# A change to a kernel

A Trainium2 kernel in raw Bass. Each change is traced through the code before it is run; then its result is given, and at the end why.

## The inputs

From the reference program:

~~~python
D_MODEL = 1024
BATCH = 1
SEQ = 128
DEPTH = 2
DEC_BATCH = 1
DEC_SEQ = 512
PAST_LEN = 128
GRID_W = 64
N_BRANCH = 3
BR_W = 512
HY_W = 512
HY_ORDER = 2
HY_SHORT = 3
HY_BANDS = 16
HY_POS_DIM = 1 + 2 * HY_BANDS
HY_FFN = 64
DA_HEADS = 4
DA_HEAD_DIM = 64
DA_V_DIM = 2 * DA_HEAD_DIM
MLA_HEADS = 8
MLA_NOPE = 64
MLA_ROPE = 32
MLA_V = 64
MLA_Q_LORA = 384
MLA_KV_LORA = 256
ROPE_BASE = 10000.0
Q_BLOCK = 128
ALPHA = (2 * DEPTH) ** 0.25
BETA = (8 * DEPTH) ** -0.25
LN_EPS = 1e-5
RMS_EPS = 1e-6
IN_SIZES = (3 * HY_W,
            2 * DA_HEADS * DA_HEAD_DIM,
            2 * DA_HEADS * DA_HEAD_DIM,
            DA_HEADS * DA_V_DIM,
            MLA_Q_LORA,
            MLA_KV_LORA,
            MLA_ROPE,
            N_BRANCH * BR_W,
            N_BRANCH * D_MODEL)
IN_SPLITS = tuple(int(v) for v in np.cumsum(IN_SIZES)[:-1])
D_IN = int(sum(IN_SIZES))
kernel_name = 'hybrid_hyena_diffattn_mla_dit_step'
~~~

The reference program's inputs, by name, type and shape:

~~~text
x_prompt: float32 [1, 128, 1024]
x_sample: float32 [1, 512, 1024]
c: float32 [1, 1024]
cache_diff_k: float32 [1, 2, 128, 2, 4, 64]
cache_diff_v: float32 [1, 2, 128, 4, 128]
cache_mla_ckv: float32 [1, 2, 128, 256]
cache_mla_krope: float32 [1, 2, 128, 32]
c_ctx: float32 [1024]
w_mod: float32 [2, 1024, 3072]
b_mod: float32 [2, 3072]
w_in: float32 [2, 1024, 8352]
hy_conv_w: float32 [2, 3, 1536]
hy_conv_b: float32 [2, 1536]
hy_ffn_w1: float32 [2, 33, 64]
hy_ffn_b1: float32 [2, 64]
hy_ffn_w2: float32 [2, 64, 64]
hy_ffn_b2: float32 [2, 64]
hy_ffn_w3: float32 [2, 64, 2048]
hy_sin_freq: float32 [2, 2, 64]
hy_log_decay: float32 [2, 2048]
hy_skip: float32 [2, 2, 512]
da_lambda: float32 [2, 4, 64]
da_subln: float32 [2, 128]
mla_q_norm: float32 [2, 384]
mla_w_uq: float32 [2, 384, 768]
mla_kv_norm: float32 [2, 256]
mla_w_ukv: float32 [2, 256, 1024]
w_branch: float32 [2, 3, 512, 1024]
w_out: float32 [2, 1024, 1024]
ln_g: float32 [2, 1024]
ln_b: float32 [2, 1024]
~~~

## The kernel

This version passes the check below. Parts that the changes do not touch are left out, as marked.

~~~python
import math
from contextlib import ExitStack
import numpy as np
import concourse.bass as bass
from concourse import mybir
DEPTH, D, LAT, CTX, PAST = 2, 1024, 512, 128, 128
NTOK = LAT + CTX
HALF = NTOK // 2
KD = D // 128
NT = NTOK // 128
HY, HY_FFN, POS = 512, 64, 33
CT = HY // 128
GRID_W = 64
DAH, DHD, DAV = 4, 64, 128
MH, MN, MR, MV = 8, 64, 32, 64
QL, KVL = 384, 256
NKEY = PAST + NTOK
LKEY = PAST + LAT
ALPHA = (2 * DEPTH) ** 0.25
LN_EPS, RMS_EPS = 1e-5, 1e-6
DA_SCALE = DHD ** -0.5
MLA_SCALE = (MN + MR) ** -0.5
T_HY, T_Q, T_K, T_V, T_DQ, T_DKV, T_KR, T_PATH, T_MERGE = 0, 12, 16, 20, 24, 27, 29, 30, 42
C_KR = 3 * HY + 3 * 512 + QL + KVL
C_PATH = C_KR + MR
D_IN = C_PATH + 3 * 512 + 3 * D
TWO_PI = 2 * math.pi
MAGIC = 1.5 * 2 ** 23
PI_HI, PI_MID = 6.28125, 0.0019350051879882812
PI_LO = TWO_PI - PI_HI - PI_MID
SLOTS = 4
VECS = [("ln_g", KD), ("ln_b", KD), ("hy_conv_w", 36), ("hy_conv_b", 12), ("hy_skip", 8), ("hy_ffn", 4), ("da_subln", 1),
        ("mla_q_norm", 3), ("mla_kv_norm", 2)]
NVEC = sum(n for _, n in VECS)
def vec(vecs, name):
    at = [n for n, _ in VECS].index(name)
    start = sum(n for _, n in VECS[:at])
    return vecs[:, start:start + VECS[at][1]]
LAG = 2
def attention_steps(tag, heads, fillers, before=None, behind=None, full=False):
# ... lines 41 to 57 left out
def path_steps(n):
    return [("path", CT * n + c) for c in range(CT)]
def merge_steps(n):
    return [(kind, KD * n + d) for d in range(KD) for kind in ("mgate", "mbranch")]
MOD_PATH, MOD_MERGE, MOD_OUT = ((0, 1, 1, 1), (0, 0, 1, 1)), ((2, 1, 2, 1, 2, 1, 2, 1), (1,) * 6 + (0, 0)), ((0, 1, 2, 1, 2, 1, 2, 0), (0,) * 8)
MODS = [[("gmod", g) for g in range(KD)] + [("nmod", g) for g in range(2 * KD if l < DEPTH - 1 else 0)] for l in range(DEPTH)]
EARLY = [sum(MOD_PATH[l]) + sum(MOD_MERGE[l]) for l in range(DEPTH)]
assert all(EARLY[l] + sum(MOD_OUT[l]) == len(MODS[l]) for l in range(DEPTH))
def mod_buffer(l, m):
    return 0 if l else m % 3 if m < EARLY[0] else 3 + (m - EARLY[0]) % 5
def mod_user(l, m):
    users = [(a, n) for a in range(DEPTH) for n in range(len(MODS[a])) if mod_buffer(a, n) == mod_buffer(l, m)]
    return users.index((l, m)), users
class ModSteps:
    def __init__(self, l):
        self.l, self.done, self.loaded = l, 0, 0
    def loads(self):
        steps = []
        while self.loaded < EARLY[self.l]:
            at, users = mod_user(self.l, self.loaded)
            if at and users[at - 1][0] == self.l and users[at - 1][1] >= self.done:
                break
            steps.append(("mload", self.loaded))
            self.loaded += 1
        return steps
    def take(self, n):
        self.done += n
        return MODS[self.l][self.done - n:self.done]
def start_steps(ahead, inside):
    s = [("ht", c) for c in range(4)] + ahead + [("two", 0)]
    for c in range(4, KD):
        s += [("ht", c), ("two", c - 3)] + inside.get(c - 3, [])
    return s + [("two", kk) for kk in range(5, KD)]
def layer_steps(l):
    if l == 0:
        p = [("pmod", g) for g in range(4)]
        f = [("ffn", 0), ("ffn", 1)] + [("filt", t) for t in range(NT)] + [("fdft", i) for i in range(5)]
        rows = [("pmrow", g) for g in range(4)]
        s = [("lam", 0)] + f[:1] + rows[:1] + f[1:2] + rows[1:2] + p[:1] + rows[2:3] + p[1:2] + f[2:4] + rows[3:] + p[2:3]
        s += f[4:5] + p[3:] + start_steps([], {2: f[5:6], 4: f[6:7]})
        s += [("conv", 0), ("conv", 1), ("fdft", 0), ("fdft", 1), ("conv", 2), ("fdft", 2), ("conv", 3), ("fdft", 3), ("fdft", 4)]
    else:
        f = [("filt", t) for t in range(NT)]
        s = [("lam", 0)] + start_steps([], {2: f[:1], 4: f[1:2]})
        s += f[2:3] + [("conv", 0), ("conv", 1)] + f[3:4] + [("conv", 2)] + f[4:] + [("conv", 3)]
        s += [("fdft", i) for i in range(5)]
    for o in range(2):
        convs = [("conv", 4 + 4 * o + c) for c in range(4)]
        if o:
            f = [("filt", NT + t) for t in range(NT)]
            s += f[:1] + convs[1:2] + f[1:3] + convs[2:3] + f[3:] + convs[3:]
            s += [("fdft", 5 + i) for i in range(5)]
        s += [("zt", 3 * o + i) for i in range(3)]
        s += [("zdft", 5 * o + i) for i in range(5)]
        s += path_steps(0) + [("qk", 0)] if o else convs + [("conv", 8)]
        s += [("inv", 4 * o + c) for c in range(4)] + [("turn", 0) if o else ("taps", 8)]
    s += [("qk", c) for c in range(1, 8)]
    for c in range(4):
        s += [("v", c)] + ([("kc", 0), ("sk", 0)] if c == 0 else [])
        if c:
            s += [("vt", c - 1)]
    s += [("vt", 3)]
    s += attention_steps("da", DAH, merge_steps(0), behind=lambda h: [("dasq", h), ("dams", h)], full=True)
    s += [("dasq", 3), ("dqkv", 0), ("dams", 3), ("dqkv", 1), ("dart", 0), ("dqkv", 2)] + [("dab", h) for h in range(DAH)]
    s += [("dqkv", 3), ("mms", 0), ("dqkv", 4), ("kr", 0), ("mms", 1)]
    p = path_steps(1)
    s += p[:1] + [("mrt", 0)] + p[1:3] + [("mb", 0), ("mb", 1)] + p[3:] + [("cc", 0), ("sc", 0)]
    s += [("mv", i) for i in range(3)]
    def head(h, t):
        now = [("mqr", h // 4)] if t == 0 and h % 4 == 0 else []
        if t == 2 and h % 2 == 0:
            now.append(("mqn", h // 2))
        if t == 3:
            now.append(("mqh", h))
        return now + ([("mk", h // 2)] if t == NT - 1 and h % 2 == 0 else [])
    s += [step for t in range(NT) for step in head(0, t)] + attention_steps("ml", MH, merge_steps(1), head)
    mods = ModSteps(l)
    for c, step in enumerate(path_steps(2)):
        s += [step] + ([("cload", 0)] if c == 0 else []) + mods.loads() + mods.take(MOD_PATH[l][c])
    for d in range(KD):
        gate, branch = merge_steps(2)[2 * d:2 * d + 2]
        s += [gate] + mods.loads() + [branch] + mods.take(MOD_MERGE[l][d])
    for d in range(KD):
        s += [("wo", d)]
        if d:
            s += [("xt", d - 1)]
        s += mods.take(MOD_OUT[l][d])
        if l < DEPTH - 1:
            s += {3: [("nffn", 0)], 4: [("nsin", 0)], 5: [("nffn", 1)], 6: [("nsin", 1)]}.get(d, [])
    return s + [("xt", KD - 1), ("ln", 0)]
STEPS = [layer_steps(l) for l in range(DEPTH)]
def owned(kind, i):
    first = {"conv": T_HY, "path": T_PATH, "mgate": T_MERGE, "qk": T_Q, "v": T_V, "dqkv": T_DQ, "kr": T_KR}
    if kind in first:
        return [("in", first[kind] + i)]
    if kind == "mbranch":
        return [("br", i)]
    return [("out", i)] if kind == "wo" else []
STREAM = [(l, kind, i, key) for l in range(DEPTH) for kind, i in STEPS[l] for key in owned(kind, i)]
TILE_AT = {}
for g_, (l_, kind_, i_, _) in enumerate(STREAM):
    TILE_AT.setdefault((l_, kind_, i_), g_)
NW = 3
NP = 5
SPLIT = [(kind, i) for kind, i in STEPS[0] if owned(kind, i)]
NSPLIT = len(SPLIT)
SPLIT_AT = {step: n for n, step in enumerate(SPLIT)}
def spectrum_user(n, j):
    o, z = divmod(n, 2)
    at = 6 * o + 3 * z
    if z:
        return (("ctx_spec", n + 1), ("spec_ready", at + 1), ("odd_ready", 3 * o + 2), ("spec_ready", at + 2), ("odd_ready", 3 * o + 3))[j]
    return (("spec_ready", at + 1), ("odd_ready", 3 * o + 1), ("spec_ready", at + 2), ("spec_ready", at + 3), ("ctx_spec", n + 1))[j]
JOBS = {
# ... lines 172 to 225 left out
PER = dict(row_ready=4, px_ready=4, ln_scaled=5, ss_ready=2 * KD, g_ready=KD + 1, h_f32=4, h_act=4, h_hi=8, h_lo=8, br_f32=12, br_hi=12, mg_hi=8, mg_ready=8,
# ... lines 227 to 253 left out
SLOT = slot_table()
# ... lines 255 to 267 left out
UPTO = upto_table()
LOW_DVE = [[SPLIT_AT["conv", 4 + c] for c in range(5)], [SPLIT_AT["path", c] for c in range(4)] + [SPLIT_AT["qk", c] for c in range(2)]]
LOW_BETWEEN = {("inv", 2): SPLIT_AT["conv", 9], ("conv", 9): SPLIT_AT["conv", 10], ("conv", 10): SPLIT_AT["conv", 11]}
LOWS = LOW_DVE[0] + list(LOW_BETWEEN.values()) + LOW_DVE[1]
def low_by_vector(l, n):
    return n in LOWS or (l == 0 and n in (0, 1))
def constants():
    f = np.float32
    pos_row = np.repeat(np.arange(LAT // GRID_W), GRID_W).astype(f)
    pos_col = np.tile(np.arange(GRID_W), LAT // GRID_W).astype(f)
    def rope(dim, reps):
        q = dim // 4
        freqs = (1.0 / (np.float32(10000.0) ** (np.arange(q, dtype=f) / q))).astype(f)
        cos, sin = [], []
        for pos in (pos_row, pos_col):
            ang = (pos[None, :] * freqs[:, None]).astype(f)
            cos += [np.cos(ang), np.cos(ang)]
            sin += [-np.sin(ang), np.sin(ang)]
        one = np.stack([np.concatenate(cos), np.concatenate(sin)], 1).astype(f)
        return np.tile(one, (reps, 1, 1))
    def feats(n):
        t = np.arange(n, dtype=f)
        ang = (f(TWO_PI / n) * t[:, None] * np.arange(1, 17, dtype=f)).astype(f)
        lin = t / f(n - 1)
        return np.concatenate([lin[:, None], np.cos(ang), -np.sin(ang)], -1).T.astype(f), lin
# ... lines 293 to 296 left out
    negt = np.stack([-lin_lat[t] for t in tok] + [-lin_ctx], 1).astype(f)
# ... lines 298 to 306 left out
    lam = np.stack([[0.8 - 0.6 * math.exp(-0.3 * l), 0.2 + 0.6 * math.exp(-0.3 * l)] for l in range(DEPTH)])
# ... lines 308 to 313 left out
def build(nc, A, O):
    f32, f32r = mybir.dt.float32, mybir.dt.float32r
    ALU = mybir.AluOpType
    ACT = mybir.ActivationFunctionType
    AX = mybir.AxisListType.X
    o_prompt, o_sample, o_k, o_v, o_ckv, o_kr = O
    x_mid = nc.dram_tensor("x_mid", (128, NT * D), f32, kind="Internal").ap()
    c_silus = nc.dram_tensor("c_silus", (2, D), f32, kind="Internal").ap()
    ctx = ExitStack()
    with ctx:
        at = [(nc.sbuf_base + 31) // 32 * 32]
        def sb(name, shape, dtype=f32, over=None):
            if over is None:
                over = at[0]
                at[0] += -(-int(np.prod(shape[1:])) * 4 // 32) * 32
                assert at[0] <= nc.sbuf_usable_end, name
            return nc.alloc_sbuf_tensor_at(name, shape, dtype, offset=over)
        Hh_at = at[0]
        Hh = sb("Hh", [128, KD, NTOK], f32r)
        Hl = sb("Hl", [128, KD, NTOK], f32r)
        pmod_w = sb("pmod_w", [128, NP, 2, KD, 128], over=Hh_at)
        late_w = sb("late_modulation_w", [128, 5, D], over=Hh_at + 4 * 5120)
        W = sb("W", [128, NW, KD, 128])
        Wh = sb("Wh", [128, 2, KD, 128], f32r)
        Wl_at = at[0]
        Wl = sb("Wl", [128, 2, KD, 128], f32r)
        cpad = sb("cpad", [128, KD, 32], over=Wl_at)
        MG = sb("MG", [128, KD * NTOK])
        br_at = at[0]
        BRh = sb("BRh", [128, CT, NTOK], f32r)
        BRl = sb("BRl", [128, CT, NTOK], f32r)
        BR = sb("BR", [128, 2 * CT * NTOK], over=br_at)
        raw = sb("raw", [128, 2, 644])
        th = sb("th", [128, 2, NTOK])
        fixed = sb("fixed", [128, 330])
        ident, ones = fixed[:, 0:128], fixed[:, 128:256]
        rope_m = sb("rope_m", [128, 2, LAT])
        negt, hmask = fixed[:, 256:261], fixed[:, 261:266]
# ... lines 352 to 375 left out
        WORK = 20640
        work = sb("work", [128, WORK])
        def area(base, off, *dims):
            n = int(np.prod(dims))
            ap = base[:, off:off + n]
            if len(dims) == 1:
                return ap
            names = "abcd"[:len(dims)]
            return ap.rearrange(f"p ({' '.join(names)}) -> p {' '.join(names)}",
                                **{c: d for c, d in zip(names, dims)})
        pmrow = area(work, 12816, 4, 128)
        ln_gc, ln_bc = vec(vecs, "ln_g"), vec(vecs, "ln_b")
        ZP = LAT + 2
        V4 = area(work, 0, CT, 642)
        G4 = area(work, 2568, CT, 642)
        feats = area(work, 5136, NTOK)[0:POS]
        rr = area(work, 5776, 2, NTOK)
        zT = area(work, 5136, NT, HY)
        tB, tC = area(work, 5136, 1024), area(work, 6160, 1024)
        PM = area(work, 7696, 2, 2, 1024)
# ... lines 396 to 399 left out
        HS = area(work, 12816, 2, 2, 1024)
        HSc = area(work, 16912, 2, HY)
        decay = area(work, 17936, 2, HY)
# ... lines 403 to 406 left out
        expld = area(BR, 2048, 2, 2, HY)
# ... lines 408 to 415 left out
        V = area(work, 5632, 6, 512)
        E = [area(work, off, 2, NTOK) for off in (8704, 8704 + 2 * NTOK, 17664)]
        PT = area(work, 11264, NT, LAT)
        PTc = area(work, 13824, 2, 128)
        OT = area(work, 14080, 4, NTOK)
# ... lines 421 to 426 left out
        Y = area(work, 0, 4, NTOK)
# ... lines 428 to 448 left out
        X = area(work, 0, NT, D)
# ... lines 450 to 458 left out
        PS = [ctx.enter_context(nc.psum_tensor(f"PS{i}", [128, 1024], f32)) for i in range(SLOTS)]
        sems = {}
        def sem(name):
            sems[name] = ctx.enter_context(nc.semaphore(name))
            return sems[name]
# ... lines 464 to 477 left out
        filter_here = sem("filter_weights_and_decays_here")
# ... lines 479 to 493 left out
        def after(name, l, count):
            return sems[name], l * PER[name] + count
        def mod_done(l, m):
            kind, i = MODS[l][m]
            return after("g_ready", l, i + 1) if kind == "gmod" else after("ss_ready", l + 1, i + 1)
        def filled(l, kind, i, j=0):
            s, u, _ = SLOT[l, kind, i, j]
            return full[s], u + 1
        def full_of(l, kind, i, j=0):
            return full[SLOT[l, kind, i, j][0]]
        def freed(l, kind, i, j=0):
            before = SLOT[l, kind, i, j][2]
            return (sems[before[0]], before[1]) if before else (consts_here, 16 * N_CONSTS)
        def tile_done(l, n):
            l, n = (l, n) if n >= 0 else (l - 1, n + NSPLIT)
            return filled(l, "two", 0, n) if n < 2 else filled(l, *SPLIT[n])
        def slot(l, kind, i, j=0):
            return PS[SLOT[l, kind, i, j][0]]
        def halves(ap):
            return ap.rearrange("p (a b) -> p a b", a=2)
        def two(ps, n=HALF, p=128):
            return ps[0:p, :].rearrange("p (a b) -> p a b", a=2)[:, :, 0:n]
        block = ctx.enter_context(nc.Block())
        N_CONSTS, N_SMALL, N_FILTER, N_DA, N_ML = 2, 2, 2, 3, 4
        @block.sync
        def _(sp):
            def weight(g):
                l, step, i, (kind, n) = STREAM[g]
                if g >= NW:
                    lb, sb_, ib, (kb, _) = STREAM[g - NW]
                    sp.wait_ge(*after("w_lo", lb, SPLIT_AT[sb_, ib] + 1))
                src = A[{"in": "w_in", "br": "w_branch", "out": "w_out"}[kind]][l, n]
                sp.dma_start(W[:, g % NW, 0:src.shape[1], :], src).then_inc(w_here[g % NW], 16)
            def first_modulation(g):
                if g >= NP:
                    sp.wait_ge(*filled(0, "pmrow", (g - NP) // 2))
                sp.dma_start(pmod_w[:, g % NP], A["w_mod"][0, 2 * g:2 * g + 2].rearrange("m p k n -> p m k n"))\
                  .then_inc(pmod_here[g % NP], 16)
            sp.dma_start(fixed[:], A["fixed"]).then_inc(consts_here, 16)
            sp.dma_start(crow, A["c_rows"]).then_inc(consts_here, 16)
            def load_x(l):
                if l == 0:
                    sp.dma_start(X[:, 0:4, :], A["x_sample"][0].rearrange("(t p) d -> p t d", p=128))\
                      .then_inc(x_here, 16)
                    sp.dma_start(X[:, 4, :], A["x_prompt"][0]).then_inc(x_here, 16)
                else:
                    sp.dma_start(X, x_mid.rearrange("p (t d) -> p t d", t=NT)).then_inc(x_here, 32)
            PART, HERE = (0, 1, 1, 2, 2, 3, 3), (feats_here, filter_here, forward_here, inverse_here)
            def layer_tables(l, part):
                if part == 0:
                    sp.dma_start(small[:, 0:NVEC + 4 * DHD + 2], A["small"][l]).then_inc(small_here, 16)
                    sp.dma_start(fw[:], A["fw"][l]).then_inc(small_here, 16)
                for n, (dst, src) in enumerate(((feats, A["feats"]), (w3.rearrange("p a b -> p (a b)"), A["w3"][l]),
                                 (expld.rearrange("p a b c -> p (a b c)"),
                                  A["hy_log_decay"][l].partition_broadcast(128)),
                                 (fwd, A["fwd"]), (fwdc, A["fwdc"]), (invc, A["invc"]), (inv, A["inv"]))):
                    if PART[n] != part:
                        continue
                    sp.dma_start(dst, src).then_inc(HERE[part], 16)
            def norm_rows(l):
                sp.dma_start(lng, A["ln_g"][l].partition_broadcast(128)).then_inc(ln_here, 16)
                sp.dma_start(lnb, A["ln_b"][l].partition_broadcast(128)).then_inc(ln_here, 16)
            layer_tables(0, 0)
            for g in range(2):
                first_modulation(g)
            layer_tables(0, 1)
            for g in range(2, NP):
                first_modulation(g)
            load_x(0)
            for g in range(NP, KD):
                first_modulation(g)
            weight(0)
            weight(1)
            layer_tables(0, 2)
            sp.wait_ge(c_rows, 1)
            sp.dma_start(c_silus, crow).then_inc(c_saved, 16)
            for l in range(DEPTH):
                for kind, i in STEPS[l]:
                    if (kind, i) == ("conv", 2) and l:
                        sp.wait_ge(*after("x_ready", l - 1, 5))
                        sp.dma_start(x_mid.rearrange("p (t d) -> p t d", t=NT), X).then_inc(x_saved, 16)
# ... lines 575 to 637 left out
        def _(pe):
# ... lines 639 to 658 left out
            def project_two(l, kk):
                pe.wait_ge(*after("h_lo", l, kk + 1))
                for i in range(2):
                    outs = [(slot(l, "two", 0, i)[:, 512 * a:512 * a + HALF], slice(HALF * a, HALF * a + HALF)) for a in range(2)]
                    if kk == 0:
                        pe.wait_ge(*freed(l, "two", 0, i))
                        pe.wait_ge(*after("w_hi", l, i + 1))
                    for out, t in outs:
# ... lines 667 to 672 left out
                    if kk == KD - 1:
                        last.then_inc(full_of(l, "two", 0, i), 1)
            def sums(ps, i, squares):
                for a in range(2):
                    for k, sq in enumerate(squares):
                        last = pe.matmul(ps[32 * i:32 * i + 32, 512 * a:512 * a + HALF], ones[:, 0:32],
                                         sq[:, HALF * a:HALF * a + HALF], start=k == 0, stop=k == len(squares) - 1)
                return last
            def spread(ps, i, rows):
                for a in range(2):
                    last = pe.matmul(ps[:, 512 * a:512 * a + HALF], ones[32 * i:32 * i + 1, :],
                                     rows[32 * i:32 * i + 1, HALF * a:HALF * a + HALF], start=True, stop=True)
                return last
            def transpose(out, in_, p=128):
                return pe.transpose(out, in_, ident[0:p, 0:p])
            def dft(l, kind, i, srcs, terms):
                pe.wait_ge(*freed(l, kind, i))
                ps = slot(l, kind, i)
                for q in range(2):
                    for n_, (row, r, c) in enumerate(terms):
                        table = fwdc[:, q, :] if r == 4 else fwd[:, row, q, :]
                        last = pe.matmul(ps[:, 512 * q:512 * q + HY], table, srcs[q ^ c][:, r, :],
                                         start=n_ == 0, stop=n_ == len(terms) - 1)
                last.then_inc(full_of(l, kind, i), 1)
            def keys(t):
                return (0, LKEY) if t < 4 else (LKEY, CTX)
            def scores(ps, q_lat, q_ctx, k, t):
                k0, n = keys(t)
                if t == 4:
                    return pe.matmul(ps[:, 0:n], q_ctx, k[:, k0:k0 + n], start=True, stop=True)
                for a in range(2):
                    last = pe.matmul(ps[:, 512 * a:512 * a + HALF], q_lat[:, 128 * t:128 * t + 128],
                                     k[:, HALF * a:HALF * a + HALF], start=True, stop=True)
                return last
            def ptrans(l, kind, u, P):
                pe.wait_ge(*freed(l, kind, u))
                ps = slot(l, kind, u)
                for kt in range(NT if u % NT < 4 else 1):
                    last = transpose(ps[:, 128 * kt:128 * kt + 128], P[:, 128 * kt:128 * kt + 128])
                last.then_inc(full_of(l, kind, u), 1)
            def values(l, kind, h, v, c0, m, pt, ptc):
                pe.wait_ge(*freed(l, kind, h))
                ps = slot(l, kind, h)
                for kt in range(NT):
                    if m == 64:
                        for a in range(2):
                            pe.matmul(ps[64 * a:64 * a + 64, 0:256], v[:, kt, c0:c0 + m], pt[:, kt, 256 * a:256 * a + 256],
                                      start=kt == 0, stop=kt == NT - 1)
                    else:
                        pe.matmul(ps[0:m, 0:LAT], v[:, kt, c0:c0 + m], pt[:, kt, :], start=kt == 0, stop=kt == NT - 1)
                pe.matmul(ps[0:m, LAT:NTOK], v[:, 5, c0:c0 + m], ptc, start=True, stop=True).then_inc(full_of(l, kind, h), 1)
            pe.wait_ge(consts_here, 16 * N_CONSTS)
            pe.wait_ge(c_silu, 1)
            for l in range(DEPTH):
                for kind, i in STEPS[l]:
                    if kind == "pmrow":
                        pe.wait_ge(*freed(l, kind, i))
                        ps = slot(l, kind, i)
                        for g in (2 * i, 2 * i + 1):
                            pe.wait_ge(pmod_here[g % NP], 16 * (g // NP + 1))
                        for k in range(KD):
                            for j in range(4):
                                last = pe.matmul(ps[32 * j:32 * j + 32, 0:128], cpad[:, k, :],
                                                 pmod_w[:, (2 * i + j // 2) % NP, j % 2, k, :], start=k == 0, stop=k == KD - 1)
                        last.then_inc(full_of(l, kind, i), 1)
                    elif kind == "pmod":
                        pe.wait_ge(*freed(l, kind, i))
                        ps = slot(l, kind, i)
                        pe.wait_ge(*after("row_ready", 0, i + 1))
                        transpose(ps[:, 0:128], pmrow[:, i]).then_inc(full_of(l, kind, i), 1)
                    elif kind == "ht":
                        pe.wait_ge(*freed(l, kind, i))
# ... lines 745 to 772 left out
                    elif kind == "filt":
# ... lines 774 to 776 left out
                        if i == 0:
                            pe.wait_ge(*after("hid_ready", l, 2))
                            pe.wait_ge(filter_here, 16 * N_FILTER * (l + 1))
                        hcol = hid[:, t:t + 509:4] if t < 4 else hid[:, LAT:NTOK]
                        for d in range(2):
# ... lines 782 to 976 left out
        def _(act):
            def link(ins):
                chain["act"] += 1
                ins.then_inc(act_chain, 1)
                act.wait_ge(act_chain, chain["act"])
            def copy(out, in_, scale=1.0):
                return act.activation(out, in_, ACT.Copy, scale=scale)
            def middle_tap(l, i):
                r, dst = raw[:, i % 2, :], V4[:, i] if i < 4 else G4[:, i % 4]
                act.wait_ge(*after("up_ready", l, i + 1))
                if l and i == 0:
                    act.wait_ge(x_saved, 16)
                if i >= 8:
                    act.wait_ge(*after("z_ready", l, i - 7))
                act.activation(dst, r[:, 1:643], ACT.Identity, scale=convw[:, 1, i:i + 1], bias=convb[:, i:i + 1])\
                   .then_inc(sems["tap_ready"], 1)
            def odd_keys(l, pair):
                if pair:
                    act.wait_ge(*filled(l, "ml_score", 2 * NT * pair - 1))
                src = slot(l, "mk", pair)[MN:2 * MN, :].rearrange("p (a b) -> p a b", a=2)[:, :, 0:NKEY // 2]
                copy(halves(mkT[0:MN, 1]), src).then_inc(sems["mk_ready"], 1)
# ... lines 998 to 1000 left out
            def high_part(l, n):
                g = TILE_AT[(l, *SPLIT[n])]
                act.wait_ge(w_here[g % NW], 16 * (g // NW + 1))
                if l or n >= 2:
                    act.wait_ge(*tile_done(l, n - 2))
                k = CT if SPLIT[n][0] == "mbranch" else KD
                copy(Wh[:, n % 2, 0:k, :], W[:, g % NW, 0:k, :]).then_inc(sems["w_hi"], 1)
            for l in range(DEPTH):
                split = 0
                for place, (kind, i) in enumerate(STEPS[l]):
# ... lines 1011 to 1017 left out
                    elif kind == "mload":
# ... lines 1019 to 1021 left out
                        act.dma_start(modw[mod_buffer(l, i)], A["w_mod_rows"][len(MODS[0]) * l + i])\
                           .then_inc(mod_here[mod_buffer(l, i)], 16)
                    elif kind == "pmrow":
                        act.wait_ge(*filled(l, kind, i))
                        copy(pmrow[:, i], slot(l, kind, i)[:, 0:128]).then_inc(sems["row_ready"], 1)
                    elif kind == "lam":
                        act.wait_ge(*after("lam_sum", l, 1))
                        act.activation(lamc[:, 4:6], lamc[:, 4:6], ACT.Exp).then_inc(sems["lam_exp"], 1)
                        act.wait_ge(filter_here, 16 * N_FILTER * (l + 1))
                        link(act.activation(expld, expld, ACT.Exp))
                        act.activation(decay, expld[:, :, 0, :], ACT.Exp, scale=negt[:, 0:1]).then_inc(sems["decay_ready"], 1)
                    elif kind == "ht":
                        if i % 2:
                            act.wait_ge(*filled(l, kind, i))
                            ps = slot(l, kind, i)
                            s, b = modcs[:, l % 2, KD + i, :], modcs[:, l % 2, i, :]
                            if i == 1:
# ... lines 1039 to 1065 left out
                    elif kind == "taps":
                        middle_tap(l, i)
                    elif kind in ("ffn", "nsin"):
                        act.wait_ge(*after("farg_ready", l + (kind == "nsin"), i + 1))
                        act.activation(hid, rr[:, 0], ACT.Sin).then_inc(sems["hid_ready"], 1)
                    elif kind == "filt":
                        o, t = divmod(i, NT)
                        if i:
                            act.wait_ge(*after("decay_used", l, i))
                            act.activation(decay, expld[:, :, o, :], ACT.Exp, scale=negt[:, t:t + 1]).then_inc(sems["decay_ready"], 1)
                    elif kind in ("fdft", "zdft"):
                        ps = slot(l, kind, i)
                        f = kind == "fdft"
                        if i % 5 == 2 - f:
                            act.wait_ge(*filled(l, kind, i))
# ... lines 1081 to 1097 left out
                    elif kind in ("path", "mgate"):
                        if kind == "path" and i < CT:
# ... lines 1100 to 1102 left out
                            act.activation(halves(path_th[:, i]), two(ps), ACT.Tanh, scale=0.5)\
                               .then_inc(sems["th_ready"], 1)
                            copy(halves(path_x[:, i]), two(ps)).then_inc(sems["px_ready"], 1)
                            continue
                        n = 12 * (i // 4) + i % 4 if kind == "path" else 12 * (i // 8) + 4 + i % 8
# ... lines 1108 to 1113 left out
                    elif kind in ("qk", "v"):
# ... lines 1115 to 1119 left out
                        elif n >= 2:
                            act.wait_ge(*after("qk_ready", l, n - 1))
                        copy(halves(raw[:, n % 2, 0:NTOK]), two(ps), DA_SCALE if n < 4 else 1.0).then_inc(sems["raw_ready"], 1)
                    elif kind == "kc":
                        act.wait_ge(*filled(l, kind, i))
# ... lines 1125 to 1157 left out
                    elif kind == "dqkv":
                        act.wait_ge(*filled(l, kind, i))
                        ps = slot(l, kind, i)
                        dst = cq[:, i] if i < 3 else ckv[:, i - 3, PAST:NKEY]
                        copy(halves(dst), two(ps)).then_inc(sems["c_raw"], 1)
                    elif kind == "kr":
                        act.wait_ge(*filled(l, kind, i))
                        copy(halves(krs), two(slot(l, kind, i), p=MR)).then_inc(sems["kr_raw"], 1)
                    elif kind == "cc":
                        act.wait_ge(*filled(l, kind, i))
# ... lines 1168 to 1200 left out
                    elif kind == "mk":
                        act.wait_ge(*filled(l, kind, i))
                        copy(halves(mkT[0:MN, 0]), two(slot(l, kind, i), NKEY // 2, MN)).then_inc(sems["mk_ready"], 1)
                        if i == 0:
                            odd_keys(l, i)
                    elif kind == "ml_score":
# ... lines 1207 to 1210 left out
                        act.activation(two_or_one(Em[i % (LAG + 1)][:, 0:n], n), two(ps) if n > CTX else ps[:, 0:n],
                                           ACT.Exp, bias=st[:, i % (LAG + 1), 0:1], accum_out=st[:, i % (LAG + 1), 2:3]).then_inc(sems["ml_exp"], 1)
                        h, t = divmod(i, NT)
                        if t == NT - 1 and h % 2 and h + 1 < MH:
# ... lines 1215 to 1241 left out
        def _(dve):
            def link(ins):
                chain["dve"] += 1
                ins.then_inc(dve_chain, 1)
                dve.wait_ge(dve_chain, chain["dve"])
            signalled = {}
            def own(name):
                signalled[name] = signalled.get(name, 0) + 1
                return sems[name], signalled[name]
            TT, TS, STT = dve.tensor_tensor, dve.tensor_scalar, dve.scalar_tensor_tensor
            def fold_pair(keep, other):
                link(TT(other, keep, other, ALU.subtract))
                link(STT(keep, keep, 2.0, other, ALU.mult, ALU.subtract))
            def wide(v, n):
                return v.rearrange("p (m c) -> p m c", c=1).to_broadcast([128, n, 2])
            def softmax_max(ps, n, out):
                return dve.tensor_reduce(out, two(ps) if n > CTX else ps[:, 0:n],
                                         mybir.AxisListType.XY if n > CTX else AX, ALU.max, negate=True)
            def da_weights(l, u):
                n, s, e = keysn(u), st[:, u % (LAG + 1)], E[u % (LAG + 1)]
                dve.wait_ge(*after("da_exp", l, 2 * u + 2))
                link(dve.reciprocal(s[:, 4:6], s[:, 2:4]))
                link(TT(s[:, 6:7], s[:, 5:6], lamc[:, 6:7], ALU.mult))
                link(TS(e[:, 0, 0:n], e[:, 0, 0:n], s[:, 4:5], None, ALU.mult))
                STT(e[:, 0, 0:n], e[:, 1, 0:n], s[:, 6:7], e[:, 0, 0:n], ALU.mult, ALU.add).then_inc(sems["da_p"], 1)
                dve.wait_ge(*own("da_p"))
            def low_part(l, n):
                if n > 1 and not low_by_vector(l, n - 1):
                    dve.wait_ge(*after("w_lo", l, n))
                g = TILE_AT[(l, *SPLIT[n])]
                dve.wait_ge(*after("w_hi", l, n + 1))
                if n > 1:
                    dve.wait_ge(*tile_done(l, n - 2))
                TT(Wl[:, n % 2], W[:, g % NW], Wh[:, n % 2].bitcast(f32), ALU.subtract).then_inc(sems["w_lo"], 1)
            def ml_weights(l, u):
                n, s, e = keysn(u), st[:, u % (LAG + 1)], Em[u % (LAG + 1)]
                dve.wait_ge(*after("ml_exp", l, u + 1))
                link(dve.reciprocal(s[:, 4:5], s[:, 2:3]))
                TS(e[:, 0:n], e[:, 0:n], s[:, 4:5], None, ALU.mult).then_inc(sems["ml_p"], 1)
                dve.wait_ge(*own("ml_p"))
            dve.wait_ge(consts_here, 16 * N_CONSTS)
            dve.wait_ge(c_sig, 1)
            link(dve.memset(cpad[:], 0.0))
            TT(cpad[:, :, 0:2], ccol[:], csig, ALU.mult).then_inc(c_silu, 1)
            dve.wait_ge(c_sig, 2)
            TT(crow, crow, csg, ALU.mult).then_inc(c_rows, 1)
            link(TS(bmods[:, :, KD:2 * KD], bmods[:, :, KD:2 * KD], 1.0, None, ALU.add))
            link(TS(bmods[:, :, 2 * KD:3 * KD], bmods[:, :, 2 * KD:3 * KD], 0.5, None, ALU.mult))
            def clear_pads():
                dve.memset(raw[:, :, 0:1], 0.0)
                dve.memset(raw[:, :, LAT + 1:LAT + 3], 0.0)
                return dve.memset(raw[:, :, 643:644], 0.0)
            for l in range(DEPTH):
                for kind, i in STEPS[l]:
                    if (kind, i) in LOW_BETWEEN:
                        low_part(l, LOW_BETWEEN[kind, i])
                    if kind == "pmod":
                        dve.wait_ge(*filled(l, kind, i))
                        ps = slot(l, kind, i)
                        for j in range(4):
                            m = 4 * i + j
                            TS(modcs[:, 0, m, :], ps[:, 32 * j:32 * j + 2], bmods[:, 0, m:m + 1], None, ALU.add)\
                                .then_inc(sems["ss_ready"], 1)
                    elif kind in ("gmod", "nmod"):
                        n = MODS[l].index((kind, i))
                        at_, m = (l, 2 * KD + i) if kind == "gmod" else (l + 1, i)
                        if n == 0:
# ... lines 1309 to 1311 left out
                        for j in range(2):
                            ins = STT(mod_early if n < EARLY[l] else mod_late, modw[mod_buffer(l, n)], scale, cb[:, j],
                                      ALU.mult, ALU.mult, accum_out=modcs[:, at_ % 2, m, j:j + 1])
                            if j == 0:
                                link(ins)
                        ins.then_inc(sems["g_ready" if kind == "gmod" else "ss_ready"], 1)
                        dve.wait_ge(*mod_done(l, n))
                        if (kind, i) == ("gmod", KD - 1):
                            gates = modcs[:, l % 2, 2 * KD:3 * KD, :]
                            TT(gates, gates, wide(bmods[:, l, 2 * KD:3 * KD], KD), ALU.add).then_inc(sems["g_ready"], 1)
                    elif kind == "lam":
# ... lines 1323 to 1325 left out
                        if l:
                            dve.wait_ge(*after("ss_ready", l, 2 * KD))
                            shift, scale = modcs[:, l % 2, 0:KD, :], modcs[:, l % 2, KD:2 * KD, :]
                            both = modcs[:, l % 2, 0:2 * KD, :]
# ... lines 1330 to 1334 left out
                        link(dve.tensor_reduce(lamc[:, 2:4], lpj[:], AX, ALU.add))
                        TS(lamc[:, 4:6], lamc[:, 2:4], 1.0, None, ALU.mult).then_inc(sems["lam_sum"], 1)
                        dve.wait_ge(*own("lam_sum"))
                    elif kind == "ht":
                        ps = slot(l, kind, i)
                        s, b = modcs[:, l % 2, KD + i, :], modcs[:, l % 2, i, :]
                        if i == 0:
                            dve.wait_ge(*after("ss_ready", l, 2 * KD))
                        if i % 2 == 0:
                            dve.wait_ge(*filled(l, kind, i))
                            h = th[:, 0]
                            TS(h[:, 0:LAT], ps[:, 0:LAT], s[:, 0:1], b[:, 0:1], ALU.mult, ALU.add)
                            TS(h[:, LAT:NTOK], ps[:, LAT:NTOK], s[:, 1:2], b[:, 1:2], ALU.mult, ALU.add)\
                                .then_inc(sems["h_f32"], 1)
                            dve.wait_ge(*own("h_f32"))
                        if l == 0 and i < 2:
                            low_part(l, i)
                        for c in [i - 1] * (i > 0) + [i] * (i == KD - 1):
                            dve.wait_ge(*after("h_hi", l, c + 1))
                            TT(Hl[:, c, :], th[:, c % 2], Hh[:, c, :].bitcast(f32), ALU.subtract).then_inc(sems["h_lo"], 1)
                            dve.wait_ge(*own("h_lo"))
                    elif (kind == "conv" and i != 8) or kind == "taps":
                        dve.wait_ge(*after("tap_ready", l, i + 1))
                        r = raw[:, i % 2, :]
# ... lines 1359 to 1377 left out
                    elif kind == "filt":
                        o, t = divmod(i, NT)
                        dve.wait_ge(*filled(l, kind, i))
                        ps = slot(l, kind, i)
                        dve.wait_ge(*after("decay_ready", l, i + 1))
                        TT(oddb[:, 0], ps[:, 0:HY], decay[:, 0], ALU.mult)
                        STT(oddb[:, 1], ps[:, 512:1024], hmask[:, t:t + 1], decay[:, 1], ALU.mult, ALU.mult)\
# ... lines 1385 to 1389 left out
                    elif kind in ("fdft", "zdft"):
# ... lines 1391 to 1393 left out
                        S = HS if f else PM
# ... lines 1395 to 1653 left out
        def _(pool):
            def minus(out, in_, high):
                return pool.tensor_tensor(out, in_, high.bitcast(f32), ALU.subtract)
            def low_part(l, n):
                g = TILE_AT[(l, *SPLIT[n])]
                if low_by_vector(l, n - 1):
                    pool.wait_ge(*after("w_lo", l, n))
                pool.wait_ge(*after("w_hi", l, n + 1))
                if l or n >= 2:
                    pool.wait_ge(*tile_done(l, n - 2))
                k = CT if SPLIT[n][0] == "mbranch" else KD
                minus(Wl[:, n % 2, 0:k, :], W[:, g % NW, 0:k, :], Wh[:, n % 2, 0:k, :])\
                    .then_inc(sems["w_lo"], 1)
# ... lines 1667 to 1684 left out
def keysn(u):
    return LKEY if u % NT < 4 else CTX
def two_or_one(e, n):
    return e.rearrange("p (a b) -> p a b", a=2) if n > CTX else e
def product(dve, link, TT, ALU, z, h, tb, tc, between):
    TT(tb, z[:, 0], h[:, 1], ALU.mult)
    link(TT(tc, z[:, 1], h[:, 1], ALU.mult))
    link(TT(z[:, 0], z[:, 0], h[:, 0], ALU.mult))
    between()
    TT(z[:, 0], z[:, 0], tc, ALU.subtract)
    link(TT(z[:, 1], z[:, 1], h[:, 0], ALU.mult))
    link(TT(z[:, 1], z[:, 1], tb, ALU.add))
def tiles(w, m=128):
    l, r, c = w.shape
    return w.reshape(l, r // 128, 128, c // m, m).transpose(0, 3, 2, 1, 4)
def columns(v):
    return v.reshape(DEPTH, -1, 128).transpose(0, 2, 1)
def before(v):
    return columns(np.roll(v, 1, 0))
def heads_first(w):
    l, r, _ = w.shape
    return w.reshape(l, r, 2, DAH, DHD).transpose(0, 1, 3, 2, 4).reshape(l, r, -1)
def laid_out(x):
    w_in = x["w_in"]
    ffn = np.stack([x["hy_ffn_b1"], x["hy_ffn_b2"], x["hy_sin_freq"][:, 0], x["hy_sin_freq"][:, 1]], -1)
    ffn = np.concatenate([ffn, ffn], 1)
# ... lines 1711 to 1714 left out
    rows = lambda a: np.broadcast_to(a.reshape(DEPTH, 1, -1), (DEPTH, 128, a[0].size))
    first = np.pad(x["hy_ffn_w1"], ((0, 0), (0, HY_FFN - POS), (0, 0)))
    return {
        "fixed": np.concatenate([k["ident"], np.ones((128, 128), np.float32), k["negt"], k["hmask"],
                                 flat(np.stack([x["c"][0], x["c_ctx"]], -1).reshape(KD, 128, 2).transpose(1, 0, 2)),
                                 flat(columns(x["b_mod"]).transpose(1, 0, 2))], 1),
        "small": np.concatenate(vecs + [rows(x["da_lambda"]), rows(k["lam_init"])], -1),
        "fw": np.stack([np.concatenate([w, w], -1) for w in (first, x["hy_ffn_w2"])], 2),
        "w3": x["hy_ffn_w3"].reshape(DEPTH, HY_FFN, 2, 2 * HY).transpose(0, 2, 1, 3).reshape(DEPTH, 128, 2 * HY),
        "w_mod": tiles(x["w_mod"][0:1, :, 0:2 * D]),
        "w_mod_rows": np.concatenate([x["w_mod"][0, :, 2 * D:], x["w_mod"][1, :, 0:2 * D], x["w_mod"][1, :, 2 * D:]], -1)
        .T.reshape(-1, 128, D),
        "c_rows": np.stack([x["c"][0], x["c_ctx"]]),
        "mla_w_uq": np.concatenate([x["mla_w_uq"].reshape(DEPTH, QL, MH, MN + MR)[..., part].reshape(DEPTH, QL, -1)
                                    for part in (slice(0, MN), slice(MN, MN + MR))], -1),
        "mla_w_ukv": x["mla_w_ukv"].reshape(DEPTH, KVL, MH, 2, MN).transpose(0, 1, 3, 2, 4).reshape(DEPTH, KVL, -1),
# ... lines 1731 to 1736 left out
INPUTS = ["x_prompt", "x_sample", "cache_diff_k", "cache_diff_v", "cache_mla_ckv", "cache_mla_krope", "hy_log_decay", "ln_g", "ln_b"]
TABLES = ["rope_da", "rope_m", "feats", "fwd", "fwdc", "inv", "invc"]
OUTPUTS = [(1, CTX, D), (1, LAT, D), (1, DEPTH, CTX, 2, DAH, DHD), (1, DEPTH, CTX, DAH, DAV), (1, DEPTH, CTX, KVL),
           (1, DEPTH, CTX, MR)]
def kernel(**inputs):
# ... lines 1742 to 1745 left out
    arrays, A = {}, {}
    tables = constants()
    for name, a in [(n, inputs[n]) for n in INPUTS] + list(laid_out(inputs).items()) + [(n, tables[n]) for n in TABLES]:
        a = np.ascontiguousarray(a)
        arrays[f"in_{name}"] = a
        A[name] = nc.dram_tensor(f"in_{name}", a.shape, mybir.dt.from_np(a.dtype), kind="ExternalInput").ap()
    outs = [nc.dram_tensor(f"out_{i}", s, f32, kind="ExternalOutput").ap() for i, s in enumerate(OUTPUTS)]
# ... lines 1753 to 1756 left out
~~~

## The check

Each version is built for the chip and then run in the instruction-level simulator with its race detector on. The run must end, and the outputs must be finite and agree with the reference within bounds. A version can fail by a data race, a semaphore race, a deadlock, NaN or inf, wrong values, a read of memory that it has not written, or a refusal by the build. The simulator fills memory that was never written with NaN and refuses most reads of bytes that still belong to an earlier tile. The race detector takes semaphore waits and drains, with what follows from them, as order. Queue order serves between TensorE's matmuls and transposes, except in the row-tile case below; on another engine it does not order a compute instruction's write after an earlier compute instruction's read, whatever the distance. It also counts as data races, when nothing orders them, two engines on one PSUM bank and 32-partition quadrant, reads included; two matmuls from different row tiles of one tiling mode into one bank and quadrant; and two Pool instructions in which different Q7 cores both read or both write the same 16 partitions, the cores being counted from each operand's start partition. A wait on an engine's compute instruction covers its earlier compute instructions. Most reads of SBUF or PSUM bytes last written under another tensor's name are refused, padding included.

## Change 1, to the kernel above

~~~diff
--- before.py
+++ after.py
@@ -90,12 +90,14 @@
     return s + [("two", kk) for kk in range(5, KD)]
 def layer_steps(l):
     if l == 0:
-        p = [("pmod", g) for g in range(4)]
-        f = [("ffn", 0), ("ffn", 1)] + [("filt", t) for t in range(NT)] + [("fdft", i) for i in range(5)]
-        rows = [("pmrow", g) for g in range(4)]
-        s = [("lam", 0)] + f[:1] + rows[:1] + f[1:2] + rows[1:2] + p[:1] + rows[2:3] + p[1:2] + f[2:4] + rows[3:] + p[2:3]
-        s += f[4:5] + p[3:] + start_steps([], {2: f[5:6], 4: f[6:7]})
-        s += [("conv", 0), ("conv", 1), ("fdft", 0), ("fdft", 1), ("conv", 2), ("fdft", 2), ("conv", 3), ("fdft", 3), ("fdft", 4)]
+        f = [("filt", t) for t in range(NT)]
+        s = [("lam", 0), ("ffn", 0)]
+        for u in range(4):
+            a, b = 2 * u, 2 * u + 1
+            s += [("pmrow", 0)] * (u == 0) + [("pmod", u), ("ht", a), ("ht", b), ("two", a)]
+            s += [("ffn", 1)] * (u == 0) + ([("pmrow", u + 1)] if u < 3 else f[1:2]) + [("two", b)] + (f[0:1] if u == 2 else [])
+        s += f[2:3] + [("conv", 0), ("conv", 1)] + f[3:4] + [("conv", 2)] + f[4:] + [("conv", 3)]
+        s += [("fdft", i) for i in range(5)]
     else:
         f = [("filt", t) for t in range(NT)]
         s = [("lam", 0)] + start_steps([], {2: f[:1], 4: f[1:2]})
@@ -158,7 +160,7 @@
 for g_, (l_, kind_, i_, _) in enumerate(STREAM):
     TILE_AT.setdefault((l_, kind_, i_), g_)
 NW = 3
-NP = 5
+NP = 4
 SPLIT = [(kind, i) for kind, i in STEPS[0] if owned(kind, i)]
 NSPLIT = len(SPLIT)
 SPLIT_AT = {step: n for n, step in enumerate(SPLIT)}
@@ -331,13 +333,11 @@
         Hh_at = at[0]
         Hh = sb("Hh", [128, KD, NTOK], f32r)
         Hl = sb("Hl", [128, KD, NTOK], f32r)
-        pmod_w = sb("pmod_w", [128, NP, 2, KD, 128], over=Hh_at)
         late_w = sb("late_modulation_w", [128, 5, D], over=Hh_at + 4 * 5120)
         W = sb("W", [128, NW, KD, 128])
         Wh = sb("Wh", [128, 2, KD, 128], f32r)
         Wl_at = at[0]
         Wl = sb("Wl", [128, 2, KD, 128], f32r)
-        cpad = sb("cpad", [128, KD, 32], over=Wl_at)
         MG = sb("MG", [128, KD * NTOK])
         br_at = at[0]
         BRh = sb("BRh", [128, CT, NTOK], f32r)
@@ -384,6 +384,8 @@
             return ap.rearrange(f"p ({' '.join(names)}) -> p {' '.join(names)}",
                                 **{c: d for c, d in zip(names, dims)})
         pmrow = area(work, 12816, 4, 128)
+        cpad = area(work, 20000, KD, 32)
+        pmod_w = [area(MG, 2048 * n, 2, KD, 128) for n in range(2)] + [area(work, 13328 + 2048 * n, 2, KD, 128) for n in range(2)]
         ln_gc, ln_bc = vec(vecs, "ln_g"), vec(vecs, "ln_b")
         ZP = LAT + 2
         V4 = area(work, 0, CT, 642)
@@ -527,7 +529,7 @@
             def first_modulation(g):
                 if g >= NP:
                     sp.wait_ge(*filled(0, "pmrow", (g - NP) // 2))
-                sp.dma_start(pmod_w[:, g % NP], A["w_mod"][0, 2 * g:2 * g + 2].rearrange("m p k n -> p m k n"))\
+                sp.dma_start(pmod_w[g % NP], A["w_mod"][0, 2 * g:2 * g + 2].rearrange("m p k n -> p m k n"))\
                   .then_inc(pmod_here[g % NP], 16)
             sp.dma_start(fixed[:], A["fixed"]).then_inc(consts_here, 16)
             sp.dma_start(crow, A["c_rows"]).then_inc(consts_here, 16)
@@ -556,14 +558,15 @@
             layer_tables(0, 0)
             for g in range(2):
                 first_modulation(g)
-            layer_tables(0, 1)
-            for g in range(2, NP):
-                first_modulation(g)
-            load_x(0)
-            for g in range(NP, KD):
-                first_modulation(g)
             weight(0)
             weight(1)
+            load_x(0)
+            for g in range(2, 6):
+                first_modulation(g)
+            layer_tables(0, 1)
+            for g in range(6, KD):
+                first_modulation(g)
+            sp.wait_ge(*filled(0, "pmrow", 2))
             layer_tables(0, 2)
             sp.wait_ge(c_rows, 1)
             sp.dma_start(c_silus, crow).then_inc(c_saved, 16)
@@ -733,7 +736,7 @@
                         for k in range(KD):
                             for j in range(4):
                                 last = pe.matmul(ps[32 * j:32 * j + 32, 0:128], cpad[:, k, :],
-                                                 pmod_w[:, (2 * i + j // 2) % NP, j % 2, k, :], start=k == 0, stop=k == KD - 1)
+                                                 pmod_w[(2 * i + j // 2) % NP][:, j % 2, k, :], start=k == 0, stop=k == KD - 1)
                         last.then_inc(full_of(l, kind, i), 1)
                     elif kind == "pmod":
                         pe.wait_ge(*freed(l, kind, i))
@@ -981,6 +984,10 @@
                 act.wait_ge(act_chain, chain["act"])
             def copy(out, in_, scale=1.0):
                 return act.activation(out, in_, ACT.Copy, scale=scale)
+            def first_decay(l):
+                act.wait_ge(filter_here, 16 * N_FILTER * (l + 1))
+                link(act.activation(expld, expld, ACT.Exp))
+                act.activation(decay, expld[:, :, 0, :], ACT.Exp, scale=negt[:, 0:1]).then_inc(sems["decay_ready"], 1)
             def middle_tap(l, i):
                 r, dst = raw[:, i % 2, :], V4[:, i] if i < 4 else G4[:, i % 4]
                 act.wait_ge(*after("up_ready", l, i + 1))
@@ -1027,9 +1034,8 @@
                     elif kind == "lam":
                         act.wait_ge(*after("lam_sum", l, 1))
                         act.activation(lamc[:, 4:6], lamc[:, 4:6], ACT.Exp).then_inc(sems["lam_exp"], 1)
-                        act.wait_ge(filter_here, 16 * N_FILTER * (l + 1))
-                        link(act.activation(expld, expld, ACT.Exp))
-                        act.activation(decay, expld[:, :, 0, :], ACT.Exp, scale=negt[:, 0:1]).then_inc(sems["decay_ready"], 1)
+                        if l:
+                            first_decay(l)
                     elif kind == "ht":
                         if i % 2:
                             act.wait_ge(*filled(l, kind, i))
@@ -1070,6 +1076,8 @@
                         act.activation(hid, rr[:, 0], ACT.Sin).then_inc(sems["hid_ready"], 1)
                     elif kind == "filt":
                         o, t = divmod(i, NT)
+                        if i == 0 and l == 0:
+                            first_decay(l)
                         if i:
                             act.wait_ge(*after("decay_used", l, i))
                             act.activation(decay, expld[:, :, o, :], ACT.Exp, scale=negt[:, t:t + 1]).then_inc(sems["decay_ready"], 1)
@@ -1281,7 +1289,7 @@
                 dve.wait_ge(*own("ml_p"))
             dve.wait_ge(consts_here, 16 * N_CONSTS)
             dve.wait_ge(c_sig, 1)
-            link(dve.memset(cpad[:], 0.0))
+            link(dve.memset(cpad, 0.0))
             TT(cpad[:, :, 0:2], ccol[:], csig, ALU.mult).then_inc(c_silu, 1)
             dve.wait_ge(c_sig, 2)
             TT(crow, crow, csg, ALU.mult).then_inc(c_rows, 1)
@@ -1299,7 +1307,7 @@
                         dve.wait_ge(*filled(l, kind, i))
                         ps = slot(l, kind, i)
                         for j in range(4):
-                            m = 4 * i + j
+                            m = 2 * i + j // 2 + KD * (j % 2)
                             TS(modcs[:, 0, m, :], ps[:, 32 * j:32 * j + 2], bmods[:, 0, m:m + 1], None, ALU.add)\
                                 .then_inc(sems["ss_ready"], 1)
                     elif kind in ("gmod", "nmod"):
@@ -1338,7 +1346,12 @@
                     elif kind == "ht":
                         ps = slot(l, kind, i)
                         s, b = modcs[:, l % 2, KD + i, :], modcs[:, l % 2, i, :]
-                        if i == 0:
+                        if l == 0 and i == 0:
+                            low_part(l, 0)
+                            low_part(l, 1)
+                        if l == 0 and i % 2 == 0:
+                            dve.wait_ge(*after("ss_ready", l, 2 * i + 4))
+                        elif i == 0:
                             dve.wait_ge(*after("ss_ready", l, 2 * KD))
                         if i % 2 == 0:
                             dve.wait_ge(*filled(l, kind, i))
@@ -1347,9 +1360,7 @@
                             TS(h[:, LAT:NTOK], ps[:, LAT:NTOK], s[:, 1:2], b[:, 1:2], ALU.mult, ALU.add)\
                                 .then_inc(sems["h_f32"], 1)
                             dve.wait_ge(*own("h_f32"))
-                        if l == 0 and i < 2:
-                            low_part(l, i)
-                        for c in [i - 1] * (i > 0) + [i] * (i == KD - 1):
+                        for c in [i - 1] * (i > 0) + [i] * (i == KD - 1) if l else (i - 1, i) if i % 2 else ():
                             dve.wait_ge(*after("h_hi", l, c + 1))
                             TT(Hl[:, c, :], th[:, c % 2], Hh[:, c, :].bitcast(f32), ALU.subtract).then_inc(sems["h_lo"], 1)
                             dve.wait_ge(*own("h_lo"))
@@ -1721,7 +1732,7 @@
         "small": np.concatenate(vecs + [rows(x["da_lambda"]), rows(k["lam_init"])], -1),
         "fw": np.stack([np.concatenate([w, w], -1) for w in (first, x["hy_ffn_w2"])], 2),
         "w3": x["hy_ffn_w3"].reshape(DEPTH, HY_FFN, 2, 2 * HY).transpose(0, 2, 1, 3).reshape(DEPTH, 128, 2 * HY),
-        "w_mod": tiles(x["w_mod"][0:1, :, 0:2 * D]),
+        "w_mod": tiles(x["w_mod"][0:1, :, 0:2 * D]).reshape(1, 2, KD, 128, KD, 128).transpose(0, 2, 1, 3, 4, 5).reshape(1, 2 * KD, 128, KD, 128),
         "w_mod_rows": np.concatenate([x["w_mod"][0, :, 2 * D:], x["w_mod"][1, :, 0:2 * D], x["w_mod"][1, :, 2 * D:]], -1)
         .T.reshape(-1, 128, D),
         "c_rows": np.stack([x["c"][0], x["c_ctx"]]),
~~~

### Trace

1. The diff, in order.
- `layer_steps(0)`: pmrow, pmod, ht, two and filt are interleaved over four trips; all fdft steps follow conv 3.
- `NP` goes from 5 to 4.
- `pmod_w` and `cpad` lose their own tensors over Hh and Wl. They become areas of MG (0..4096) and work (13328..17424, 20000..20256).
- SP order: weights 0 and 1 and x come earlier, filter tables later, and a new wait `filled(0, "pmrow", 2)` precedes table part 2.
- ACT: `first_decay` moves from `lam` to filt 0 in layer 0.
- DVE: pmod column index, low_part(0/1) placement, `ss_ready` counts, h_lo pairing.
- Host: `w_mod` tile order.

2. Step list. Trip u=0 gives pmrow 0, pmod 0, ht 0, ht 1, two 0, ffn 1, pmrow 1, two 1. Trip u=2 gives pmod 2, ht 4, ht 5, two 4, pmrow 3, two 5, filt 0. Trip u=3 gives pmod 3, ht 6, ht 7, two 6, filt 1, two 7. After that come filt 2, conv 0, conv 1, filt 3, conv 2, filt 4, conv 3 and fdft 0..4. Each filt occurs once and in order, and ffn 1 precedes filt 0. From conv 0 on the order equals layer 1's. `slot_table` and `upto_table` are partly left out, so slot numbers cannot be formed.

3. Modulation values. `tiles` gives 16 tiles, 8 shift then 8 scale. `reshape(1, 2, KD, ...)` with the transpose puts (g, half) at 2g+half, so DMA g brings shift g and scale g. In pmrow i, j picks buffer `(2 * i + j // 2) % NP` and half `j % 2`. The column `2 * i + j // 2 + KD * (j % 2)` gives for i=0: 0, 8, 1, 9; for i=2: 4, 12, 5, 13; for i=3: 6, 14, 7, 15. The +1 on bmods covers columns 8..15, the scales. These agree.

4. Buffer reuse with NP=4. g=4,5 wait for pmrow 0, the reader of g=0,1. g=6,7 wait for pmrow 1, the reader of g=2,3. Arrival counts: pmrow 2 waits `16 * (4 // 4 + 1)` = 32 on semaphores 0 and 1, which is two loads each. A second load on one semaphore starts only after the first was waited for, so no early completion can fill the count.

5. Can SP hang? pmrow 0 needs g=0,1 and cpad. pmrow 1 stands behind two 0, which needs weights 0 and 1 and x; SP issues all of these before the wait for g=4. Filter tables come before the wait for pmrow 1, while filt 0 comes later. pmrow 2 needs g=4,5, issued ahead of the new wait. weight(2) serves conv 2's tile, after two 7. No cycle appears in the printed SP order.

6. Bytes. pmrow is 12816..13328; pmod_w[2] is 13328..15376 and pmod_w[3] is 15376..17424; decay is 17936..18960; cpad is 20000..20256, inside WORK = 20640. HS 12816..16912 and HSc 16912..17936 overlap the work buffers, but they are filled by fdft, whose PE work comes after pmrow 3 and pmod 3. X ends at 5120. MG 0..4096 lies inside 5120, and buffers 0 and 1 are last read by pmrow 2, exactly what the new SP wait names before table part 2. The places of fwd, fwdc, w3 and hid are left out, so their overlap is not decided here. Names: MG and work are themselves the tensors written by DMA or memset and then read, so the refusal over names does not arise.

7. cpad. `link(dve.memset(cpad, 0.0))` is followed by TT on columns 0..1 and `c_silu`, and PE waits `c_silu`. Removing it from over Wl also removes the hazard with low_part, which now runs before pmrow 1. Had cpad stayed in Wl, pmrow 1 would read overwritten bytes; the move closes that.

8. DVE at ht. ht 0 waits `ss_ready` 4 and ht 2 waits 8, ht 4 waits 12, ht 6 waits 16; each pmod adds 4, and pmod u stands ahead of ht 2u on the same queue. At odd i the pair (i-1, i) is subtracted, so h_lo reaches 2, 4, 6, 8; `two` kk waits kk+1 and always follows ht of its pair. th[:,0] is rewritten at ht 2 only after `own("h_lo")` and h_hi for both, so its readers are finished.

9. low_part(0,0) and (0,1) now precede h_f32 of ht 0 and wait w_hi 1 and 2. Could ACT issue high_part only after h_f32? `high_part` itself waits only on w_here for n<2. Its call site (lines 1011 to 1017 or 1039 to 1065) is left out, so a cycle cannot be shown from the print.

10. ACT at odd ht reads modcs. Does it order after pmod? The body of `if i == 1:` is left out and unchanged. If it waited for `ss_ready` 16, only 4 would be there: pmod 3 stands behind two 0, which needs h_lo 1, which needs h_hi 2 from ht 1, and all would stop. If ACT instead follows DVE through h_f32, the order holds: the DVE wait of 4u+4 precedes h_f32. The printed lines settle neither; this is the largest open risk.

11. first_decay. In layer 0, filt 0 on ACT waits filter_here, exponentiates expld under `link`, then writes decay; DVE waits decay_ready 1. PE's filt 0 also waits filter_here. Decay i≥1 still waits decay_used. In layer 1 the call stays in `lam`. The count per layer is unchanged.

12. Operands: the list form `pmod_w[n][:, j % 2, k, :]` is a [128,128] fp32 SBUF read, legal for TensorE; outputs still start at partitions 32j and each transpose keeps its shape.

13. Weighing. Every printed dependency was re-derived to match the new order. The riskiest new access is table part 2 landing over a modulation buffer, closed by `sp.wait_ge(*filled(0, "pmrow", 2))` if those tables lie in MG. A hang at ACT's ht 1 (step 10) is the chief alternative, resting on an unseen line. The forecast is a pass, with moderate confidence.

Verdict before the run: it passes the check (chance of passing: 56 in 100).

### Result

The version passed the check. It also gave the right result on a Trainium2 chip.

## Why change 1 passed

A near version read memory that it had not written, or went out of bounds:

~~~text
RuntimeError: Attempt to read data for sbuf tensor cpad_55 (id: 12) accessed memory that's potentially conflicting with
  - Wl_54 (line 332, 
~~~

From that version to this one:

~~~diff
--- before.py
+++ after.py
@@ -96,5 +96,5 @@
             a, b = 2 * u, 2 * u + 1
             s += [("pmrow", 0)] * (u == 0) + [("pmod", u), ("ht", a), ("ht", b), ("two", a)]
-            s += [("ffn", 1)] * (u == 0) + [("pmrow", u + 1)] * (u < 3) + [("two", b)] + (f[0:1] if u == 2 else f[1:2] if u == 3 else [])
+            s += [("ffn", 1)] * (u == 0) + ([("pmrow", u + 1)] if u < 3 else f[1:2]) + [("two", b)] + (f[0:1] if u == 2 else [])
         s += f[2:3] + [("conv", 0), ("conv", 1)] + f[3:4] + [("conv", 2)] + f[4:] + [("conv", 3)]
         s += [("fdft", i) for i in range(5)]
@@ -339,5 +339,4 @@
         Wl_at = at[0]
         Wl = sb("Wl", [128, 2, KD, 128], f32r)
-        cpad = sb("cpad", [128, KD, 32], over=Wl_at)
         MG = sb("MG", [128, KD * NTOK])
         br_at = at[0]
@@ -386,4 +385,5 @@
                                 **{c: d for c, d in zip(names, dims)})
         pmrow = area(work, 12816, 4, 128)
+        cpad = area(work, 20000, KD, 32)
         pmod_w = [area(MG, 2048 * n, 2, KD, 128) for n in range(2)] + [area(work, 13328 + 2048 * n, 2, KD, 128) for n in range(2)]
         ln_gc, ln_bc = vec(vecs, "ln_g"), vec(vecs, "ln_b")
@@ -1290,5 +1290,5 @@
             dve.wait_ge(consts_here, 16 * N_CONSTS)
             dve.wait_ge(c_sig, 1)
-            link(dve.memset(cpad[:], 0.0))
+            link(dve.memset(cpad, 0.0))
             TT(cpad[:, :, 0:2], ccol[:], csig, ALU.mult).then_inc(c_silu, 1)
             dve.wait_ge(c_sig, 2)
~~~

The place most easily broken is `cpad`, the operand that `pmrow` multiplies. Change 1 runs `low_part(l, 0)` and `low_part(l, 1)` at `ht` 0, and these write `Wl[:, n % 2]`, both buffers. `pmrow` 1, 2 and 3 come later in the step list and still read `cpad[:, k, :]`.

In the near version `cpad` was `sb("cpad", [128, KD, 32], over=Wl_at)`, the first 1024 bytes per partition of `Wl`. The message says a read of `cpad_55` met memory "potentially conflicting with" `Wl_54`: bytes last written under another tensor's name. It names the tensors, not the instruction; likely the reader is `pmrow` 1, the first step after `low_part(l, 0)` that reads `cpad`. The deciding rule is the check's own, borne out by the message. The values would be wrong too, since weight residues would stand where the conditioning columns were; that chip outcome is not run.

`cpad = area(work, 20000, KD, 32)` prevents this: it takes 20000..20256 of `work`, clear of `pmrow`, the two modulation buffers in `work`, which end at 17424, and `decay`, which ends at 18960. The kernel before the change kept the overlap safely, because all four `pmrow` steps preceded `ht` 0 and so the first `low_part`.

The trace in hindsight. Step 7 decided it: it saw that `cpad` left in `Wl` would be overwritten before `pmrow` 1, which is the near version's failure. Step 6 placed `cpad` inside `work`. Step 13 ranked another access as riskiest, table part 2 over a modulation buffer.

Step 10 is false in one link: `two` 0 needs h_lo 1, and at `ht` 1 that subtraction waits `after("h_hi", l, c + 1)` with c = 0, so h_hi 1 and not 2. It is `two` 1 that needs h_lo 2 and so h_hi 2; it also precedes pmod 3, so the conditional hang stands. Step 2 goes too far in "From conv 0 on the order equals layer 1's": this holds only up to `path_steps(2)`, since the steps from `mods.loads()` and `mods.take` differ by layer and only layer 0 has `nffn` and `nsin`.

Steps 2, 6, 9 and 10 rested on left-out lines. The pass settles the hang doubts of steps 9 and 10 and, for the check, step 6's table overlap.

To carry over. When steps are interleaved so that a buffer's overlay owner is written earlier, list every later read of the overlaid tensor and confirm that it has bytes of its own.
